# A change to a kernel

A Trainium2 kernel in Tile. Each change is traced through the code before it is run; then its result is given, and at the end why.

## The inputs

From the reference program:

~~~python
D_MODEL = 1024
BATCH = 1
SEQ = 1024
DEPTH = 2
EPS = 1e-6
GRID_W = 64
D_MIX = D_MODEL
HEAD_DIM = 64
ATT_HEADS = (D_MIX // 2) // HEAD_DIM
ATT_KV_HEADS = 2
ATT_GROUP = ATT_HEADS // ATT_KV_HEADS
ATT_WIDTH = ATT_HEADS * HEAD_DIM
KV_WIDTH = ATT_KV_HEADS * HEAD_DIM
ATT_SCALE = HEAD_DIM ** -0.5
Q_BLOCK = 128
ROPE_THETA = 10000.0
ROPE_AXIS_DIM = HEAD_DIM // 2
HGRN_WIDTH = D_MIX // 4
HGRN_DK = 64
HGRN_DV = 64
HGRN_HEADS = HGRN_WIDTH // HGRN_DV
HGRN_CHUNK = 16
CONV_WIDTH = D_MIX - ATT_WIDTH - HGRN_WIDTH
CONV_KERNEL = 31
CONV_PAD = (CONV_KERNEL - 1) // 2
D_FF = 4 * D_MODEL
IN_COLS = ATT_WIDTH + 2 * KV_WIDTH + 5 * HGRN_WIDTH + 2 * CONV_WIDTH
kernel_name = "hybrid_parallel_heads_encoder"
_drawn_inputs = setup_inputs
def setup_inputs(seed: int = 0) -> dict:
    key = jax.random.key(seed)
    ks = jax.random.split(key, 16)
    n = lambda k, shape: jax.random.normal(k, shape, jnp.float32)
    return {
        "x": n(ks[0], (BATCH, SEQ, D_MODEL)),
        "w_in": n(ks[1], (DEPTH, D_MODEL, IN_COLS)) * D_MODEL ** -0.5,
        "w_out": n(ks[2], (DEPTH, D_MIX, D_MODEL)) * D_MIX ** -0.5,
        "norm_mix": 1.0 + 0.05 * n(ks[3], (DEPTH, D_MODEL)),
        "norm_mlp": 1.0 + 0.05 * n(ks[4], (DEPTH, D_MODEL)),
        "q_norm": 1.0 + 0.05 * n(ks[5], (DEPTH, HEAD_DIM)),
        "k_norm": 1.0 + 0.05 * n(ks[6], (DEPTH, HEAD_DIM)),
        "hgrn_lb_fwd": 0.5 * n(ks[7], (DEPTH, HGRN_WIDTH)),
        "hgrn_lb_bwd": 0.5 * n(ks[8], (DEPTH, HGRN_WIDTH)),
        "hgrn_norm": 1.0 + 0.05 * n(ks[9], (DEPTH, HGRN_WIDTH)),
        "conv_w": n(ks[10], (DEPTH, CONV_KERNEL, CONV_WIDTH)) * CONV_KERNEL ** -0.5,
        "conv_b": 0.02 * n(ks[11], (DEPTH, CONV_WIDTH)),
        "conv_ln_g": 1.0 + 0.05 * n(ks[12], (DEPTH, CONV_WIDTH)),
        "conv_ln_b": 0.02 * n(ks[13], (DEPTH, CONV_WIDTH)),
        "w_mlp_in": n(ks[14], (DEPTH, D_MODEL, D_FF)) * D_MODEL ** -0.5,
        "w_mlp_out": n(ks[15], (DEPTH, D_FF, D_MODEL)) * D_FF ** -0.5,
    }
def setup_inputs(seed=0):
    import zlib
    import numpy as np
    out = dict(_drawn_inputs(seed))
    spreads = {}
    factors = {'q_norm': 8.0, 'k_norm': 8.0, 'hgrn_norm': 2.9, 'conv_b': 3.613, 'conv_ln_b': 7.071}
    for name, (base, spread) in spreads.items():
        noise = np.random.default_rng([zlib.crc32(name.encode()), seed]).standard_normal(out[name].shape)
        drawn = base * np.exp(spread * noise) if base else spread * noise
        out[name] = __import__('jax').numpy.asarray(drawn.astype(out[name].dtype))
    for name, factor in factors.items():
        out[name] = (out[name] * factor).astype(out[name].dtype)
    return out
~~~

## The kernel

This version passes the check below. Parts that the changes do not touch are left out, as marked.

~~~python
from contextlib import ExitStack
import numpy as np
import concourse.bass as bass
import concourse.tile as tile
from concourse import mybir
from concourse._compat import with_exitstack
F32 = mybir.dt.float32
F32R = mybir.dt.float32r
I32 = mybir.dt.int32
U8 = mybir.dt.uint8
AF = mybir.ActivationFunctionType
ALU = mybir.AluOpType
AX = mybir.AxisListType
P = 128
L = 1024
DM = 1024
KT = DM // P
DFF = 4096
DEPTH = 2
ZT = 20
EPS = 1e-6
CK = 31
CPAD = 15
LEVELS = (2, 4, 8, 16, 32, 64)
NPAIR = DFF // P // 2
SG = 4
ZORDER = (16, 18, 17, 19, 6, 10, 12, 14, 8, 5, 4, 0, 1, 2, 3, 7, 11, 13, 15, 9)
PAR = {}
_n = 0
for _name, _w in (
    ("nmix", 8), ("nmlp", 8), ("qn", 1), ("kn", 1), ("lbf", 2), ("lbb", 2), ("hn", 2),
    ("cw", 2 * CK), ("cb", 2), ("lg", 2), ("lb", 2),
):
    PAR[_name] = (_n, _w)
    _n += _w
NPAR = _n
@with_exitstack
def tile_hybrid_trunk(
    ctx: ExitStack,
    tc: tile.TileContext,
    xin: bass.AP,
    w_in: bass.AP,
    w_out: bass.AP,
    w1: bass.AP,
    w2: bass.AP,
    par_d: bass.AP,
    const_d: bass.AP,
    rope_d: bass.AP,
    mask_d: bass.AP,
    out: bass.AP,
):
    nc = tc.nc
    cnt = [0]
    def nm(s):
        cnt[0] += 1
        return f"{s}_{cnt[0]}"
    class Pool:
        def __init__(self, name, side="left", space=None):
            self.st = ExitStack()
            kw = {} if space is None else {"space": space}
            if space is None:
                kw["side"] = side
            self.p = self.st.enter_context(tc.tile_pool(name=nm(name), bufs=1, **kw))
        def t(self, shape, tag, bufs=1, dt=F32):
            return self.p.tile(list(shape), dt, tag=tag, name=nm(tag), bufs=bufs)
        def close(self):
            self.st.close()
    dram = Pool("dram", space=bass.MemoryType.DRAM)
    psum = Pool("psum", space=bass.MemoryType.PSUM)
    cst = Pool("cst")
    wp = Pool("wp")
    sp_ = Pool("sp")
    for p in (dram, psum, cst, wp, sp_):
        ctx.callback(p.close)
    mixd = dram.t([4, P, L], "mixd")
    xd = dram.t([KT, P, L], "xd")
    qd = dram.t([4, P, L], "qd")
    kd = dram.t([P, L], "kd")
    gd = dram.t([2, P, L], "gd")
    xmd = dram.t([KT, P, L], "xmd")
    ad = dram.t([DFF // P, P, L], "ad")
    def ps2():
        return psum.t([P, 2, 512], "S2", bufs=2)
    def psc():
        return psum.t([P, 512], "c", bufs=2)
    def pse():
        return psum.t([P, 512], "e", bufs=2)
    def tmp(shape=(P, L), dt=F32):
        return sp_.t(shape, "tmp", bufs=4, dt=dt)
    def x8(shape=(P, L), dt=F32):
        return sp_.t(shape, "x8", bufs=8, dt=dt)
    par = cst.t([P, DEPTH, NPAR], "par")
    cons = cst.t([P, 260], "cons")
    masks = cst.t([P, len(LEVELS), P], "masks", dt=U8)
    ident = cons[:, 0:128]
    hsel = cons[:, 128:130]
    ones = cons[:, 130:131]
    mean_w = cons[:, 131:132]
    same_head = cons[:, 132:260]
    def pv(l, name, i=0, w=1):
        o, n = PAR[name]
        return par[:, l, o + i : o + i + w]
    lbt = cst.t([P, DEPTH, 2, 2], "lbt")
    oml = cst.t([P, DEPTH, 2, 2], "oml")
    e_ = cst.t([P, DEPTH, 2, 2], "lbe")
    m_ = cst.t([P, 2, 2], "lbm")
    def lower_bounds():
        lbv = [
            par[:, l, PAR["lbf"][0] : PAR["lbf"][0] + 4].rearrange("p (a b) -> p a b", a=2) for l in range(DEPTH)
        ]
        nc.vector.tensor_tensor(m_, lbv[0], lbv[1], op=ALU.max)
        for l in range(DEPTH):
            nc.vector.tensor_tensor(e_[:, l], lbv[l], m_, op=ALU.subtract)
        nc.scalar.activation(e_, e_, AF.Exp)
        nc.vector.tensor_tensor(m_, e_[:, 0], e_[:, 1], op=ALU.add)
        nc.vector.reciprocal(m_, m_)
        for l in range(DEPTH):
            nc.vector.tensor_tensor(e_[:, l], e_[:, l], m_, op=ALU.mult)
        nc.vector.tensor_tensor(lbt[:, 0], e_[:, 0], e_[:, 0], op=ALU.subtract)
        nc.vector.tensor_tensor(m_, e_[:, 0], e_[:, 1], op=ALU.add)
        nc.vector.tensor_tensor(lbt[:, 1], m_, e_[:, 0], op=ALU.subtract)
        nc.vector.tensor_scalar(oml, lbt, -1.0, 1.0, op0=ALU.mult, op1=ALU.add)
    def rstd(src, n, scale):
        a = cst.t([P, 16], "nwa", bufs=2)[:, :n]
        y = cst.t([P, 16], "nwy", bufs=3)[:, :n]
        t = cst.t([P, 16], "nwt", bufs=2)[:, :n]
        nc.vector.tensor_scalar(a, src, scale, EPS, op0=ALU.mult, op1=ALU.add)
        nc.vector.tensor_scalar(y.bitcast(I32), a.bitcast(I32), -0.5, 1597463007.0, op0=ALU.mult, op1=ALU.add)
        for _ in range(3):
            nc.vector.scalar_tensor_tensor(t, y, -0.5, y, op0=ALU.mult, op1=ALU.mult)
            nc.vector.tensor_tensor(t, t, a, op=ALU.mult)
            nc.vector.scalar_tensor_tensor(y, t, 1.5, y, op0=ALU.add, op1=ALU.mult)
        return y
    def tok_sums(dst, src, rhs):
        n = rhs.shape[1]
        for tt in range(8):
            nc.tensor.matmul(
                dst[:, tt * n : (tt + 1) * n], src[:, tt * P : (tt + 1) * P], rhs, start=True, stop=True
            )
    def widen(compact, heads):
        w = tmp((P, 8, heads, P // heads))
        nc.scalar.activation(
            w,
            compact.rearrange("p (a b) -> p a b", b=heads).unsqueeze(3).to_broadcast([P, 8, heads, P // heads]),
            AF.Copy,
        )
        return w.rearrange("p a b c -> p a (b c)")
    def flip(w, half):
        b = pse()
        for q in range(4):
            nc.tensor.transpose(b[:, q * P : (q + 1) * P], w[:, half * 4 + q], ident)
        return b
    wsrc, wready = [], []
    for l in range(DEPTH):
        wsrc += [(w_in[l, c], nc.vector) for c in ZORDER]
        wsrc += [(w_out[l, j], nc.gpsimd) for j in range(KT)]
    def wnext(ahead=2):
        wahead(ahead + 1)
        return wready.pop(0)
    def wahead(n):
        while wsrc and len(wready) < n:
            wready.append(wtile(*wsrc.pop(0)))
    def wtile(src, eng):
        raw = wp.t([P, 1024], "raw", bufs=2)
        nc.sync.dma_start(raw, src)
        hi = wp.t([P, 1024], "whi", bufs=3, dt=F32R)
        lo = wp.t([P, 1024], "wlo", bufs=3, dt=F32R)
        nc.scalar.activation(hi, raw, AF.Copy)
        eng.tensor_tensor(lo, raw, hi.bitcast(F32), op=ALU.subtract)
        return hi, lo
    def split(x, hi, lo, g=None, eng=nc.vector):
        if g is None:
            nc.scalar.activation(hi, x, AF.Copy)
            eng.tensor_tensor(lo, x, hi.bitcast(F32), op=ALU.subtract)
        else:
            nc.scalar.activation(hi, x, AF.Copy, scale=g)
            nc.vector.scalar_tensor_tensor(lo, x, g, hi.bitcast(F32), op0=ALU.mult, op1=ALU.subtract)
    def dense(*a):
        drain(dense_steps(*a))
    def dense_steps(zp, whi, wlo, xs, order=range(KT)):
        order = list(order)
        for k in order:
            wh = whi[:, k * P : (k + 1) * P]
# ... lines 184 to 186 left out
            for w, xx, first, last in ((wh, xh, f, False), (wh, xl, False, False), (wl, xh, False, z)):
                for h in range(2):
                    nc.tensor.matmul(
                        zp[h] if type(zp) is list else zp[:, h, :], w, xx[:, h * 512 : (h + 1) * 512], start=first, stop=last
                    )
            yield
    def norm_stats(ssq):
        sp = pse()
        tok_sums(sp, ssq, ones)
        rc = cst.t([P, 8], "Rc", bufs=2)
        nc.vector.tensor_copy(rc, rstd(sp[:, 0:8], 8, 1.0 / DM))
        w = widen(rc, 1)
        rb = sp_.t([P, L], "Rb")
        for h in range(2):
            nc.scalar.activation(rb[:, h * 512 : (h + 1) * 512], flip(w, h), AF.Copy)
        return rc, rb
    class Norm:
        def __init__(self, gain):
            self.xs, self.gain, self.order, self.sums = [None] * KT, gain, [], 0
            self.ssq = tmp()
        def add(self, k, x, sq=True):
            xh = xsp.t([P, L], "xs", bufs=16, dt=F32R)
            xl = xsp.t([P, L], "xs", bufs=16, dt=F32R)
            split(x, xh, xl, self.gain(k))
            self.xs[k] = (xh, xl)
            self.order.append(k)
            if sq:
                self.square(x)
        def square(self, x, eng=nc.gpsimd):
            if self.sums == 0:
                nc.scalar.activation(self.ssq, x, AF.Square)
            else:
                sq = tmp()
                nc.scalar.activation(sq, x, AF.Square)
                eng.tensor_tensor(self.ssq, self.ssq, sq, op=ALU.add)
            self.sums += 1
        def done(self):
            self.rc, self.rb = norm_stats(self.ssq)
            return self.rc, self.rb
    def halves(t):
        return t[:, 0:512], t[:, 512:1024]
    def drain(gen):
        for _ in gen:
            pass
    xsp = Pool("xs")
    norm = Norm(lambda k: pv(0, "nmix", k))
    xk = [x8() for _ in range(KT)]
    for k in range(KT):
        if k < 2:
            wready.append(wtile(*wsrc.pop(0)))
            nc.sync.dma_start(*((par, par_d) if k == 0 else (cons, const_d)))
        nc.sync.dma_start(xk[k], xin[k])
        norm.add(k, xk[k], sq=False)
    for k in range(KT):
        norm.square(xk[k], nc.vector)
    lower_bounds()
    for l in range(DEPTH):
        src_d = xin if l == 0 else xd
        xs = norm.xs
        hg = Pool("hg", side="right")
        zcols = list(ZORDER)
        def norm_now(got=[]):
            if not got:
                got.append(norm.done())
            return got[0]
        def zsteps(col, then):
            assert zcols.pop(0) == col
            whi, wlo = wnext()
            if col == ZORDER[2]:
                zp = [psc(), psc()]
            else:
                zp = ps2()
            yield from dense_steps(zp, whi, wlo, xs, norm.order)
            then(zp if type(zp) is list else zp.rearrange("p a b -> p (a b)"))
            yield
        def ztile(col):
            got = []
            drain(zsteps(col, got.append))
            return got[0]
        def evac(zp, dst):
            rb = norm_now()[1]
            if type(zp) is list:
                for o, z, b in zip(halves(dst), zp, halves(rb)):
                    nc.vector.tensor_tensor(o, z, b, op=ALU.mult)
            else:
                nc.vector.tensor_tensor(dst, zp, rb, op=ALU.mult)
        us = []
        def conv_in(i):
            a, s, got = tmp(), tmp(), []
            yield from zsteps(16 + i, got.append)
            for k, _ in enumerate(zsteps(18 + i, got.append)):
                if k == (4 if l == 0 else 0):
                    norm_now()
                yield
            evac(got[0], a)
            evac(got[1], s)
            nc.scalar.activation(s, s, AF.Sigmoid)
            u = x8()
            nc.gpsimd.tensor_tensor(u, a, s, op=ALU.mult)
            us.append(u)
        def conv(i):
            u = us[i]
            y = x8()
            wof = PAR["cw"][0] + i * CK
            nc.vector.tensor_scalar(
                y, u, par[:, l, wof + CPAD : wof + CPAD + 1], pv(l, "cb", i), op0=ALU.mult, op1=ALU.add
            )
            for tap in range(CK):
# ... lines 295 to 301 left out
                )
                yield
            ys.append(y)
        def conv_all():
            yield from conv(0)
            yield from conv(1)
            yield from conv_tail(ys)
        ys = []
        def conv_tail(ys):
            both = tmp()
            nc.gpsimd.tensor_tensor(both, ys[0], ys[1], op=ALU.add)
            yield
            sp = pse()
            tok_sums(sp, both, mean_w)
# ... lines 316 to 318 left out
            for h in range(2):
                b = flip(w, h)
                for y in ys:
                    sl = y[:, h * 512 : (h + 1) * 512]
                    nc.vector.tensor_tensor(sl, sl, b, op=ALU.subtract)
            sq = []
            for y in ys:
                q = tmp()
                nc.scalar.activation(q, y, AF.Square)
                sq.append(q)
            nc.gpsimd.tensor_tensor(sq[0], sq[0], sq[1], op=ALU.add)
            yield
            sp = pse()
            tok_sums(sp, sq[0], mean_w)
# ... lines 333 to 338 left out
            for i, y in enumerate(ys):
                s = tmp()
                nc.gpsimd.tensor_scalar(y, y, pv(l, "lg", i), pv(l, "lb", i), op0=ALU.mult, op1=ALU.add)
                nc.scalar.activation(s, y, AF.Sigmoid)
                nc.gpsimd.tensor_tensor(s, s, y, op=ALU.mult)
                nc.sync.dma_start(mixd[2 + i], s)
        class Hgrn:
            def __init__(self, ls, mid=lambda: None):
                self.ls = ls
                X = self.X = hg.t([P, 4, L], "X")
                T = self.T = hg.t([P, 2, L], "T")
# ... lines 350 to 415 left out
            def scores(self, lev):
                X = self.X
# ... lines 418 to 448 left out
            def core(self):
# ... lines 450 to 482 left out
                for d in range(2):
                    U = pse()
# ... lines 485 to 536 left out
                for h in range(2):
                    sl = o[:, h * 512 : (h + 1) * 512]
                    nc.vector.tensor_tensor(sl, sl, flip(w, h), op=ALU.mult)
                nc.sync.dma_start(mixd[ls], o)
                yield
        drain(conv_in(0))
        drain(conv_in(1))
        cg = conv_all()
        rc, rb = norm_now()
        if l == 0:
            mraw = x8((P, len(LEVELS), P))
            nc.sync.dma_start(mraw, mask_d)
            nc.vector.tensor_copy(masks, mraw)
        h0 = Hgrn(0)
        ropeC = x8()
        ropeS = x8()
        nc.sync.dma_start(ropeC, rope_d[0])
        nc.sync.dma_start(ropeS, rope_d[1])
        swap = [(i + 16) % 32 for i in range(32)]
        def rope(x):
            sh = tmp()
            nc.vector.stream_shuffle(sh, x, swap)
            nc.gpsimd.tensor_tensor(x, x, ropeC, op=ALU.mult)
            nc.vector.tensor_tensor(sh, sh, ropeS, op=ALU.mult)
            nc.vector.tensor_tensor(x, x, sh, op=ALU.add)
        VS = []
        def vpart(zp):
            v = tmp()
            evac(zp, v)
            yield
            VS[:] = [x8((P, 8, P), dt=F32R) for _ in range(2)]
            for hf in range(2):
                vp = pse()
# ... lines 570 to 573 left out
                for g in range(2):
                    hi = VS[g][:, hf * 4 : hf * 4 + 4, 0:64]
                    nc.scalar.activation(hi, vp[:, :, 64 * g : 64 * g + 64], AF.Copy)
                    nc.vector.tensor_tensor(
                        VS[g][:, hf * 4 : hf * 4 + 4, 64:128], vp[:, :, 64 * g : 64 * g + 64], hi.bitcast(F32),
                        op=ALU.subtract,
                    )
        def kpart(zp):
            kz = tmp()
            evac(zp, kz)
            sq = tmp()
            nc.scalar.activation(sq, kz, AF.Square)
            yield
            sp = pse()
            tok_sums(sp, sq, hsel)
            krw = widen(rstd(sp[:, 0:16], 16, 1.0 / 64), 2)
            nc.gpsimd.tensor_scalar(kz, kz, pv(l, "kn"), 0.0, op0=ALU.mult, op1=ALU.add)
            rope(kz)
            for h in range(2):
                sl = kz[:, h * 512 : (h + 1) * 512]
                nc.vector.tensor_tensor(sl, sl, flip(krw, h), op=ALU.mult)
            nc.sync.dma_start(kd, kz)
        r2 = cst.t([P, 8], "r2")
        nc.vector.tensor_tensor(r2, rc, rc, op=ALU.mult)
        nqc = cst.t([P, 4, 16], "nqc")
        def qpart(zp, j):
            qz = tmp()
            sq = tmp()
            nc.scalar.activation(sq, zp, AF.Square)
            nc.scalar.activation(qz, zp, AF.Copy, scale=pv(l, "qn"))
            yield
            sp = pse()
            tok_sums(sp, sq, hsel)
# ... lines 607 to 615 left out
            rope(qz)
            nc.sync.dma_start(qd[j], qz)
        def qkv():
            rest = []
            def start(part):
                rest.append(part)
                next(part)
            for col, part in [(5, vpart), (4, kpart)] + [(j, lambda zp, j=j: qpart(zp, j)) for j in range(4)]:
                for k, _ in enumerate(zsteps(col, lambda zp: start(part(zp)))):
                    if k == 2 and rest:
                        drain(rest.pop(0))
                    yield
            drain(rest.pop(0))
        qg = qkv()
# ... lines 630 to 632 left out
        drain(qg)
        while not ys[1:]:
            next(cg)
        KH, KL = [], []
        def keys(g):
            kk = tmp()
            nc.sync.dma_start(kk[0:64], kd[64 * g : 64 * g + 64])
            nc.sync.dma_start(kk[64:128], kd[64 * g : 64 * g + 64])
            kh = x8(dt=F32R)
            kl = x8(dt=F32R)
            split(kk, kh, kl)
            KH.append(kh)
            KL.append(kl)
        units = [(h, half, qt) for h in range(8) for half in range(2) for qt in range(4)]
        QSs, Ps, PTs, mrs = {}, {}, {}, {}
        def att_query(hf):
            h, half, _ = units[hf * 4]
            j, hh = h // 2, h % 2
            qq, QS = halves(x8()) if hf == 0 else (tmp((P, 512)), None)
            for r in range(2):
                nc.sync.dma_start(
                    qq[64 * r : 64 * r + 64], qd[j, 64 * hh : 64 * hh + 64, half * 512 : half * 512 + 512]
                )
            QS = ap_.t([P, 512], "QS", bufs=2, dt=F32R) if QS is None else QS.bitcast(F32R)
            nc.scalar.activation(QS, qq, AF.Copy)
            eng = nc.gpsimd if hf > 1 else nc.vector
            eng.tensor_tensor(QS[64:128], qq[64:128], QS[64:128].bitcast(F32), op=ALU.subtract)
            QSs[hf] = QS
        def att_scores(u):
            h, half, qt = units[u]
            j, hh, g = h // 2, h % 2, h // 4
            S = ps2()
            qs = QSs[u // 4][:, qt * P : (qt + 1) * P]
            for kk, first in ((KH[g], True), (KL[g], False)):
                for hb in range(2):
                    nc.tensor.matmul(
                        S[:, hb, :], qs, kk[:, hb * 512 : (hb + 1) * 512], start=first, stop=not first
                    )
            mx = cst.t([P, 4], "mx", bufs=4)
            ci = (half * 4 + qt) * 2 + hh
            if u == 0:
                Pt = x8((P, 2, 512))
            elif u == 1:
                Pt = hg.t([P, 2, 512], "m4", bufs=5)
            else:
# ... lines 678 to 682 left out
            nc.vector.reciprocal(mx[:, 3:4], mx[:, 2:3])
            nc.gpsimd.tensor_scalar(Pt, Pt, mx[:, 3:4], 0.0, op0=ALU.mult, op1=ALU.add)
            Ps[u] = Pt
        att_query(0)
# ... lines 687 to 693 left out
        def att_flip(u, hb):
# ... lines 695 to 703 left out
            lo = pl[:, :, (u % 2) * P : (u % 2 + 1) * P]
            src = t.rearrange("p (a b) -> p a b", a=4)
            nc.scalar.activation(hi, src, AF.Copy)
            nc.vector.tensor_tensor(lo, src, hi.bitcast(F32), op=ALU.subtract)
        PVs = {}
        def att_values(pr, hb):
            h, half, _ = units[pr * 2]
            j, hh, g = h // 2, h % 2, h // 4
            if j not in mrs:
                mrs[j] = x8()
            if pr % 2 == 0 and hb == 0:
                PVs[0] = pse()
            pvp = PVs[0]
            cs = slice((pr % 2) * 256, (pr % 2) * 256 + 256)
            n = 0
            for kb in range(4):
                for pt in PTs[(pr, hb)]:
                    nc.tensor.matmul(
                        pvp[:, cs], VS[g][:, hb * 4 + kb, :], pt[:, kb, :],
                        start=hb == 0 and n == 0, stop=hb == 1 and n == 7,
                    )
                    n += 1
            if pr % 2 == 1 and hb == 1:
                rows = slice(64 * hh, 64 * hh + 64)
                ot = tmp((P, 2, 512))
                nc.scalar.activation(ot[rows, 0], pvp[64:128], AF.Copy)
                nc.scalar.activation(ot[rows, 1], pvp[0:64], AF.Copy)
                nc.gpsimd.tensor_tensor(
                    mrs[j][rows, half * 512 : half * 512 + 512], ot[rows, 0], ot[rows, 1], op=ALU.add
                )
        mixs = [None] * KT
        def mix_split(k, raw, pool, tag, bufs, eng=nc.vector):
            mh = pool.t([P, L], tag, bufs=bufs, dt=F32R)
            ml = pool.t([P, L], tag, bufs=bufs, dt=F32R)
            split(raw, mh, ml, eng=eng)
            mixs[k] = (mh, ml)
        NU = len(units)
        mxp = None
        todo = [6, 7, 4, 5]
        for u in range(NU):
            if u % 4 == 0 and u + 4 < NU:
                att_query(u // 4 + 1)
            if u + 2 < NU:
# ... lines 747 to 750 left out
            att_flip(u, 1)
            if gen is not None and u % 2 == 0:
                try:
                    next(gen)
                except StopIteration:
                    gen = None
                    hg.close()
                    mxp = Pool("mx", side="right")
            if mxp is not None:
                if todo:
                    k = todo.pop(0)
                    mr = tmp()
                    nc.sync.dma_start(mr, mixd[(k - 4) % 4])
                    mix_split(k, mr, mxp, "mx", 12)
                for j in (0, 1):
                    if u >= 16 * j + 18 and mixs[j] is None:
                        mix_split(j, mrs[j], mxp, "mx", 12)
        att_values(NU // 2 - 1, 0)
        att_values(NU // 2 - 1, 1)
        ap_.close()
        xsp = Pool("xs")
        for j in (2, 3):
            mix_split(j, mrs[j], xsp, "xs", 16, nc.vector)
        xT = []
        norm = Norm(lambda k: None)
        for j in range(KT):
            xt = tmp()
            nc.sync.dma_start(xt, src_d[j])
            whi, wlo = wnext(min(2, KT - 1 - j))
            zp = ps2()
            dense(zp, whi, wlo, mixs, (6, 7, 4, 5, 0, 1, 2, 3))
            nc.vector.tensor_tensor(xt, xt, zp.rearrange("p a b -> p (a b)"), op=ALU.add)
            nc.sync.dma_start(xmd[j], xt)
            norm.square(xt, nc.vector if j == KT - 1 else nc.gpsimd)
            xT.append(x8())
            nc.scalar.activation(xT[j], xt, AF.Copy, scale=pv(l, "nmlp", j))
        mxp.close()
        mtp = Pool("mt", side="right")
        xs = norm.xs
        last_l = l == DEPTH - 1
        def m_t():
            return mtp.t([P, L], "m", bufs=14)
        def b_t():
            return xsp.t([P, L], "xs", bufs=16)
        def parts(src, box):
            hi, lo = halves(box.bitcast(F32R))
            a = nc.scalar.activation(hi, src, AF.Copy)
            v = nc.vector.tensor_tensor(lo, src, hi.bitcast(F32), op=ALU.subtract)
            if chain is not None:
                for e, i in zip("av", (a, v)):
                    if e in chain:
                        tc.add_manual_dep(i.ins, chain[e].name, mybir.DependencyInfo(
                            mybir.DependencyClass.NoSync, mybir.DependencyReason.DATA), reason="order")
                    chain[e] = i.ins
            return hi, lo
        chain = {}
        def add(dst, a, b):
            nc.gpsimd.tensor_tensor(dst, a, b, op=ALU.add)
        def sub(dst, a, b):
            nc.gpsimd.tensor_tensor(dst, a, b, op=ALU.subtract)
        PASSES = ((0, 0), (0, 1), (1, 0))
        R4 = range(4)
        def unit(kh, n, kt):
            return xT[4 * kh + kt][:, n * 512 : (n + 1) * 512]
        BC, B = {}, {}
        def x_parts(name):
            if name == "M1":
                B[1] = [unit(0, 0, kt) for kt in R4]
                BC[name] = [parts(B[1][kt], b_t()) for kt in R4]
                B[2] = [unit(0, 1, kt) for kt in R4]
            elif name == "M2":
                B[3] = [unit(1, 0, kt) for kt in R4]
                BC[name] = [parts(B[3][kt], b_t()) for kt in R4]
                B[4] = [unit(1, 1, kt) for kt in R4]
            elif name == "M5":
                BC[name] = []
                for kt in R4:
                    nc.vector.tensor_tensor(B[1][kt], B[2][kt], B[1][kt], op=ALU.subtract)
                    BC[name].append(parts(B[1][kt], b_t()))
            elif name == "M3":
                BC[name] = [parts(B[4][kt], m_t()) for kt in R4]
            elif name == "M6":
                for kt in R4:
                    sub(B[2][kt], B[4][kt], B[2][kt])
                    nc.vector.tensor_tensor(B[4][kt], B[4][kt], B[1][kt], op=ALU.subtract)
                BC[name] = [parts(B[4][kt], m_t()) for kt in R4]
            elif name == "M4":
                for kt in R4:
                    sub(B[3][kt], B[3][kt], B[4][kt])
                BC[name] = [parts(B[3][kt], m_t()) for kt in R4]
            else:
                BC[name] = [parts(B[2][kt], m_t() if kt < 2 else b_t()) for kt in R4]
        wflip = [0]
        def w_box():
            wflip[0] += 1
            return wp.t([P, 1024], "whi" if wflip[0] % 2 else "wlo", bufs=3)
        raws, S, WC = {}, {}, {}
        def load_pair(p):
            raws[p] = []
            for i in range(2):
                t = wp.t([P, 1024], "raw", bufs=2) if p % 2 == 0 else b_t()
                nc.sync.dma_start(t, w1[l, 2 * p + i])
                raws[p].append(t)
        def spare(p):
            return tmp() if p % 2 == 0 else x8()
        def w_parts(p, name):
            (a11, a12), (a21, a22) = halves(raws[p][0]), halves(raws[p][1])
            if name == "M1":
                S[p] = halves(spare(p))
                add(S[p][0], a21, a22)
                src = a11
            elif name == "M2":
                src = a12
            elif name == "M5":
                sub(a11, S[p][0], a11)
                src = S[p][0]
            elif name == "M3":
                sub(a12, a12, a11)
                src = a12
            elif name == "M6":
                sub(a21, a22, a11)
                src = a11
            else:
                src = a22 if name == "M4" else a21
            WC[p, name] = parts(src, w_box())
        st = {}
        def product(p, name):
            d = st.setdefault(p, {})
            if name in ("M1", "M5"):
                d["P" if name == "M1" else "R"] = psc() if name == "M1" else pse()
            elif name == "M2":
                d["Q"], d["S"] = (lambda t: (t[:, 0, :], t[:, 1, :]))(ps2())
            bank = d[{"M1": "P", "M6": "P", "M7": "P", "M2": "Q", "M4": "S", "M5": "R", "M3": "R"}[name]]
            w = WC.pop((p, name))
            n = 0
            for kt in R4:
                for i, j in PASSES:
                    nc.tensor.matmul(
                        bank, w[i][:, kt * P : (kt + 1) * P], BC[name][kt][j],
                        start=n == 0 and name not in ("M6", "M7", "M3"), stop=n == 11,
                        skip_group_check=True,
                    )
                    n += 1
            def join(m, h, a, b):
                o = d["o"][m][:, h * 512 : (h + 1) * 512]
                nc.vector.tensor_tensor(o, a, b, op=ALU.add)
                nc.vector.scalar_tensor_tensor(
                    o, o, 0.0, rb[:, h * 512 : (h + 1) * 512], op0=ALU.max, op1=ALU.mult
                )
                nc.scalar.activation(o, o, AF.Square)
            if name == "M1":
                d["m1"], d["r5"] = halves(spare(p))
                nc.scalar.activation(d["m1"], bank, AF.Copy)
            elif name == "M2":
                d["o"] = [spare(p), spare(p)]
                join(0, 0, bank, d["m1"])
            elif name == "M5":
                nc.scalar.activation(d["r5"], bank, AF.Copy)
            elif name == "M3":
                nc.scalar.activation(d["m1"], bank, AF.Copy)
            elif name == "M6":
                join(0, 1, bank, d["m1"])
                nc.sync.dma_start(ad[2 * p], d["o"][0])
            elif name == "M7":
                nc.scalar.activation(S[p][1], bank, AF.Copy)
                join(1, 1, bank, d["r5"])
                join(1, 0, d["S"], S[p][1])
                nc.sync.dma_start(ad[2 * p + 1], d["o"][1])
        seq = [(p, n) for p in range(NPAIR) for n in ("M1", "M5", "M2", "M3", "M6", "M4", "M7")]
        WT, AT, ST, CB = {}, {}, {}, {}
        NAMES = ("M1", "M2", "M5", "M3", "M6", "M7", "M4")
        def load2(sg, i):
            for q in range(SG):
                f = 2 * (sg * SG + q) + i
                early = i == 0 and q < 2
                t = x8() if early else m_t()
                nc.sync.dma_start(t, w2[l, f])
                a = x8() if early or i == 1 else m_t()
                nc.sync.dma_start(a, ad[f])
                WT[q, i], AT[q, i] = t, a
        AHEAD = 4
        nload, nsplit = 0, 0
        for k, (p, name) in enumerate(seq):
            while nload < NPAIR and nload <= max(1, p + 1):
                load_pair(nload)
                nload += 1
            while nsplit < len(seq) and nsplit <= k + AHEAD:
                if seq[nsplit][1] not in BC:
                    x_parts(seq[nsplit][1])
                w_parts(*seq[nsplit])
                nsplit += 1
            product(p, name)
            if k == 1:
                rc, rb = norm.done()
            if k == 7 - AHEAD:
                chain = None
            if k == len(seq) - 10:
                load2(0, 0)
        if not last_l:
            norm = Norm(lambda k: pv(l + 1, "nmix", k))
        xT = []
        def reload(ks):
            for k in ks:
                xT.append(b_t() if k < 4 else m_t())
                nc.sync.dma_start(xT[k], xmd[k])
        reload(range(6))
        def parts2(sg, name, q):
            if q == 0 and (name == "M2" or name == "M1" and sg > 0):
                load2(sg, 0 if name == "M1" else 1)
                if sg == 0:
                    reload(range(6, KT))
            def tsub(dst, x, y):
                (nc.vector if sg == 0 else nc.gpsimd).tensor_tensor(dst, x, y, op=ALU.subtract)
            w0, a0 = (halves(t[q, 0]) for t in (WT, AT))
            a11, a21 = w0
            b11, b12 = a0
            if name == "M1":
                src = (a11, b11)
            else:
                a12, a22 = halves(WT[q, 1])
                b21, b22 = halves(AT[q, 1])
            if name == "M2":
                s, t = ST[q] = halves(tmp())
                add(s, a21, a22)
                src = (a12, b21)
            elif name == "M5":
                tsub(b11, b12, b11)
                sub(a11, ST[q][0], a11)
                src = (ST[q][0], b11)
            elif name == "M3":
                sub(a12, a12, a11)
                tsub(ST[q][1], b22, b11)
                src = (a12, b22)
            elif name == "M6":
                sub(a21, a22, a11)
                tsub(b12, b22, b12)
                src = (a11, ST[q][1])
            elif name == "M7":
                tsub(b21, b21, ST[q][1])
                src = (a21, b12)
            elif name == "M4":
                src = (a22, b21)
            if q < 3:
                boxes = b_t(), b_t()
            else:
                boxes = wp.t([P, 1024], "whi", bufs=3), wp.t([P, 1024], "wlo", bufs=3)
            CB[sg, name, q] = [parts(x, box) for x, box in zip(src, boxes)]
        stages = [(sg, n) for sg in range(DFF // P // 2 // SG) for n in NAMES]
        bank = {}
        TARGET = {
            "M1": ((0, 0),), "M2": ((0, 0),), "M6": ((0, 1),), "M4": ((1, 0),), "M7": ((1, 0), (1, 1)),
            "M5": ((1, 1),), "M3": ((0, 1),),
        }
        nparts = 0
        for k, (sg, name) in enumerate(stages):
            final = sg == stages[-1][0]
            if name == "M1":
                two = [ps2(), ps2()]
                bank["P"] = [two[dt % 2][:, dt // 2, :] for dt in R4]
            elif name in ("M2", "M4", "M5"):
                bank["Q"] = [psc() if dt % 2 else pse() for dt in R4]
            banks = bank["P" if name in ("M1", "M6", "M7") else "Q"]
            if final and name == "M4":
                wahead(2)
            for dt in R4:
                while nparts < min(4 * len(stages), 4 * k + dt + 6):
                    parts2(*stages[nparts // 4], nparts % 4)
                    nparts += 1
                n = 0
                for q in range(SG):
                    w, a = CB[sg, name, q]
                    for i, j in PASSES:
                        nc.tensor.matmul(
                            banks[dt], w[i][:, dt * P : (dt + 1) * P], a[j],
                            start=n == 0 and name not in ("M6", "M7", "M3"), stop=n == 3 * SG - 1,
                            skip_group_check=True,
                        )
                        n += 1
                for m, h in TARGET[name]:
                    x = xT[4 * m + dt]
                    sl = x[:, h * 512 : (h + 1) * 512]
                    nc.vector.tensor_tensor(sl, sl, banks[dt], op=ALU.add)
                if final and last_l and name == "M7":
                    nc.sync.dma_start(out[4 + dt, :, 512:1024], xT[4 + dt][:, 512:1024])
                if final and name in ("M6", "M4"):
                    j = dt + (4 if name == "M4" else 0)
                    if last_l:
                        cols = slice(0, 1024 if name == "M6" else 512)
                        nc.sync.dma_start(out[j, :, cols], xT[j][:, cols])
                    else:
                        norm.add(j, xT[j])
                        nc.sync.dma_start(xd[j], xT[j])
        mtp.close()
    xsp.close()
def host_layout(inputs):
    f = lambda n: np.asarray(inputs[n])
    c = np.ascontiguousarray
    x = c(f("x").reshape(L, DM).T).reshape(KT, P, L)
    w_in = c(f("w_in").reshape(DEPTH, KT, P, ZT, P).transpose(0, 3, 2, 1, 4)).reshape(DEPTH, ZT, P, DM)
    w_out = c(f("w_out").reshape(DEPTH, KT, P, KT, P).transpose(0, 3, 2, 1, 4)).reshape(DEPTH, KT, P, DM)
    w1 = c(f("w_mlp_in").reshape(DEPTH, KT, P, DFF // P, P).transpose(0, 3, 2, 1, 4)).reshape(DEPTH, DFF // P, P, DM)
    w2 = c(f("w_mlp_out").reshape(DEPTH, DFF // P, P, DM))
    par = np.zeros((P, DEPTH, NPAR), np.float32)
    def put(name, a):
        o, w = PAR[name]
        par[:, :, o : o + w] = a.reshape(P, DEPTH, w)
# ... lines 1057 to 1092 left out
    return {
        "x_t": x, "w_in_t": w_in, "w_out_t": w_out, "w1_t": w1, "w2_t": w2,
        "par_t": par, "cons_t": cons, "rope_t": rope, "masks_t": masks,
    }
def kernel(**inputs):
    import concourse.bacc as _bacc
    from concourse.bass_utils import run_bass_kernel_spmd as _run
    nc = _bacc.Bacc("TRN2", target_bir_lowering=False, num_devices=1)
    arrays = host_layout(inputs)
    args = [
        nc.dram_tensor(n, a.shape, mybir.dt.from_np(a.dtype), kind="ExternalInput").ap()
        for n, a in arrays.items()
    ]
    o = nc.dram_tensor("out_t", (KT, P, L), F32, kind="ExternalOutput").ap()
# ... lines 1107 to 1112 left out
~~~

## The check

Each version is built for the chip and then run in the instruction-level simulator with its race detector on. The run must end, and the outputs must be finite and agree with the reference within bounds. A version can fail by a data race, a semaphore race, a deadlock, NaN or inf, wrong values, a read of memory that it has not written, or a refusal by the build. The simulator fills memory that was never written with NaN and refuses most reads of bytes that still belong to an earlier tile. Tile gives a tile its slot at its first write; tiles of one tag take their slots in the order in which the code first writes them, while other ready work may be reordered; a deadlock over slots is found when the kernel is built.

## Change 1, to the kernel above

~~~diff
--- before.py
+++ after.py
@@ -24,6 +24,7 @@
 LEVELS = (2, 4, 8, 16, 32, 64)
 NPAIR = DFF // P // 2
 SG = 4
+NAMES = ("M1", "M2", "M5", "M3", "M6", "M7", "M4")
 ZORDER = (16, 18, 17, 19, 6, 10, 12, 14, 8, 5, 4, 0, 1, 2, 3, 7, 11, 13, 15, 9)
 PAR = {}
 _n = 0
@@ -78,7 +79,7 @@
     kd = dram.t([P, L], "kd")
     gd = dram.t([2, P, L], "gd")
     xmd = dram.t([KT, P, L], "xmd")
-    ad = dram.t([DFF // P, P, L], "ad")
+    ad = dram.t([DFF // P // 2, 7, P, 512], "ad")
     def ps2():
         return psum.t([P, 2, 512], "S2", bufs=2)
     def psc():
@@ -809,6 +810,20 @@
         def sub(dst, a, b):
             nc.gpsimd.tensor_tensor(dst, a, b, op=ALU.subtract)
         PASSES = ((0, 0), (0, 1), (1, 0))
+        def store_halves(p, names, t):
+            for n, h in zip(names, halves(t)):
+                nc.sync.dma_start(ad[p, NAMES.index(n)], h)
+        def side(p, o, c, d):
+            (b11, b12), (b21, b22) = halves(o[0]), halves(o[1])
+            (t1, t2), (t3, t4) = halves(c), halves(d)
+            nc.sync.dma_start(ad[p, NAMES.index("M1")], b11)
+            store_halves(p, ("M2", "M3"), o[1])
+            nc.gpsimd.tensor_tensor(t1, b12, b11, op=ALU.subtract)
+            nc.gpsimd.tensor_tensor(t2, b22, t1, op=ALU.subtract)
+            store_halves(p, ("M5", "M6"), c)
+            nc.gpsimd.tensor_tensor(t4, b21, t2, op=ALU.subtract)
+            nc.gpsimd.tensor_tensor(t3, b22, b12, op=ALU.subtract)
+            store_halves(p, ("M7", "M4"), d)
         R4 = range(4)
         def unit(kh, n, kt):
             return xT[4 * kh + kt][:, n * 512 : (n + 1) * 512]
@@ -910,24 +925,27 @@
                 nc.scalar.activation(d["m1"], bank, AF.Copy)
             elif name == "M6":
                 join(0, 1, bank, d["m1"])
-                nc.sync.dma_start(ad[2 * p], d["o"][0])
             elif name == "M7":
                 nc.scalar.activation(S[p][1], bank, AF.Copy)
                 join(1, 1, bank, d["r5"])
                 join(1, 0, d["S"], S[p][1])
-                nc.sync.dma_start(ad[2 * p + 1], d["o"][1])
+                side(p, d["o"], x8(), x8())
         seq = [(p, n) for p in range(NPAIR) for n in ("M1", "M5", "M2", "M3", "M6", "M4", "M7")]
-        WT, AT, ST, CB = {}, {}, {}, {}
-        NAMES = ("M1", "M2", "M5", "M3", "M6", "M7", "M4")
+        WT, AS, ST, CB = {}, {}, {}, {}
         def load2(sg, i):
             for q in range(SG):
-                f = 2 * (sg * SG + q) + i
-                early = i == 0 and q < 2
-                t = x8() if early else m_t()
-                nc.sync.dma_start(t, w2[l, f])
-                a = x8() if early or i == 1 else m_t()
-                nc.sync.dma_start(a, ad[f])
-                WT[q, i], AT[q, i] = t, a
+                t = b_t() if sg == 0 and i == 0 else m_t()
+                nc.sync.dma_start(t, w2[l, 2 * (sg * SG + q) + i])
+                WT[q, i] = t
+        def load_a(sg, name):
+            for h in range(2):
+                t = b_t() if sg == 0 and name == "M1" else m_t()
+                q = sg * SG + 2 * h
+                nc.sync.dma_start(
+                    t.rearrange("p (q t) -> p q t", q=2),
+                    ad[q : q + 2, NAMES.index(name)].rearrange("q p t -> p q t"),
+                )
+                yield from halves(t)
         AHEAD = 4
         nload, nsplit = 0, 0
         for k, (p, name) in enumerate(seq):
@@ -946,55 +964,52 @@
                 chain = None
             if k == len(seq) - 10:
                 load2(0, 0)
+                AS[0, "M1"] = list(load_a(0, "M1"))
         if not last_l:
             norm = Norm(lambda k: pv(l + 1, "nmix", k))
         xT = []
         def reload(ks):
             for k in ks:
-                xT.append(b_t() if k < 4 else m_t())
+                xT.append(b_t())
                 nc.sync.dma_start(xT[k], xmd[k])
-        reload(range(6))
+        reload(range(KT))
         def parts2(sg, name, q):
             if q == 0 and (name == "M2" or name == "M1" and sg > 0):
                 load2(sg, 0 if name == "M1" else 1)
-                if sg == 0:
-                    reload(range(6, KT))
-            def tsub(dst, x, y):
-                (nc.vector if sg == 0 else nc.gpsimd).tensor_tensor(dst, x, y, op=ALU.subtract)
-            w0, a0 = (halves(t[q, 0]) for t in (WT, AT))
-            a11, a21 = w0
-            b11, b12 = a0
+            if q == 0:
+                for n in (name, NAMES[(NAMES.index(name) + 1) % 7]):
+                    g = sg + (n == "M1" and name == "M4")
+                    if (g, n) not in AS and g < DFF // P // 2 // SG:
+                        AS[g, n] = list(load_a(g, n))
+            a11, a21 = halves(WT[q, 0])
+            if name != "M1":
+                a12, a22 = halves(WT[q, 1])
             if name == "M1":
-                src = (a11, b11)
-            else:
-                a12, a22 = halves(WT[q, 1])
-                b21, b22 = halves(AT[q, 1])
-            if name == "M2":
-                s, t = ST[q] = halves(tmp())
-                add(s, a21, a22)
-                src = (a12, b21)
+                src = a11
+            elif name == "M2":
+                ST[q] = tmp((P, 512))
+                add(ST[q], a21, a22)
+                src = a12
             elif name == "M5":
-                tsub(b11, b12, b11)
-                sub(a11, ST[q][0], a11)
-                src = (ST[q][0], b11)
+                sub(a11, ST[q], a11)
+                src = ST[q]
             elif name == "M3":
                 sub(a12, a12, a11)
-                tsub(ST[q][1], b22, b11)
-                src = (a12, b22)
+                src = a12
             elif name == "M6":
                 sub(a21, a22, a11)
-                tsub(b12, b22, b12)
-                src = (a11, ST[q][1])
+                src = a11
             elif name == "M7":
-                tsub(b21, b21, ST[q][1])
-                src = (a21, b12)
-            elif name == "M4":
-                src = (a22, b21)
-            if q < 3:
+                src = a21
+            else:
+                src = a22
+            if q == 0:
+                boxes = x8(), x8()
+            elif q < 3:
                 boxes = b_t(), b_t()
             else:
                 boxes = wp.t([P, 1024], "whi", bufs=3), wp.t([P, 1024], "wlo", bufs=3)
-            CB[sg, name, q] = [parts(x, box) for x, box in zip(src, boxes)]
+            CB[sg, name, q] = [parts(x, box) for x, box in zip((src, AS[sg, name][q]), boxes)]
         stages = [(sg, n) for sg in range(DFF // P // 2 // SG) for n in NAMES]
         bank = {}
         TARGET = {
~~~

### Trace

1. The diff, hunk by hunk:
   - `NAMES` moves to module level, unchanged.
   - `ad` goes from `[32, P, L]` to `[16, 7, P, 512]` in DRAM.
   - `store_halves` and `side` are new: GpSimd subtracts into two tiles `c`, `d`, plus DMAs into `ad`.
   - `product`: the two `ad` stores become `side(p, d["o"], x8(), x8())`, two more tiles of tag `x8` per pair.
   - `load2` loads only `w2`, into `b_t()` (tag `xs`) for sg 0, i 0, else `m_t()`. `load_a` loads one operand for two pairs per tile.
   - `AS[0, "M1"]` is loaded at k = 102.
   - `reload` puts all eight `xT` tiles in `b_t()`. Before, `xT[0..3]` were in `xs` and `xT[4..7]` in `m`.
   - `parts2` loses its B-side subtractions; boxes are `x8` for q 0, `b_t` for q 1 and 2, `whi`/`wlo` for q 3.

2. Do the stored operands match the ones computed before? Before: M5 used b12−b11, M6 used b22−(b12−b11), M7 used b22−b12, M4 used b21 minus M6's operand. `side` computes t1 = b12−b11, t2 = b22−t1, t4 = b21−t2 and t3 = b22−b12, and stores `("M5","M6")` from `c` and `("M7","M4")` from `d`. M1, M2 and M3 get b11, b21, b22. All seven agree. Weight operands are also unchanged.

3. Are shapes and indices right? `ad[q : q + 2, i]` is [2, 128, 512], rearranged to [128, 2, 512], which matches `t` viewed as `p q t`. For sg = 3, h = 1, q is 14 and the slice ends at 16, the bound. Each tile yields two halves, so `AS[sg, name][q]` is pair 4·sg + q. For M4 at sg 3, g = 4 fails `g < 4`, so nothing is read out of range.

4. Are the new instructions legal? The GpSimd subtractions in `side` read `o` and `c` and write `c` and `d`, all SBUF; the Trainium skill's PSUM page forbids GpSimd only PSUM operands. All operands are fp32 and 512 wide. DMA stays between SBUF and DRAM.

5. Is each `ad` read preceded by its write? `load_a(0, "M1")` is coded after product 102 (pair 14). It reads pairs 0 to 3, whose `side` calls are at k = 6, 13, 20, 27. The later groups are loaded after the whole first loop. Tile tracks the DRAM tile's read-after-write. No gap.

6. Do the extra `x8` tiles block in the first phase? Tag order is S[1] at k = 3, c0 and d0 at 6, m1/r5 of pair 1 at 7, two `o` at 9, c1 and d1 at 13: eight. The original eight `xT` tiles are read last by the `x_parts` of k ≤ 2, with no need of these slots. S[3] comes at k = 17, after c0 and d0 can drain through their DMAs. A middle odd pair holds six of its own and can take the previous pair's two. This closes.

7. `xs` at the phase change: 14 boxes of `BC` plus two raws for pair 15 fill 16. The six new loads (four `w2`, two `AS`) and eight reloads wait for products 105 to 111, none of which needs a new `xs` tile. They proceed.

8. `xs` at stage (0, M1): eight `xT`, four `WT`, two `AS` make 14; q = 1's boxes make 16. The q = 2 first box takes the first `AS` tile's slot, freed after q = 0 and 1 are split. Can the second box get one? The other `AS` tile is its own source. The q = 1 boxes free once their matmuls for all four dt have run; those go to four different banks and are ready, so they may be scheduled ahead of dt 0, q 2. It is tight but has an exit through reordering.

9. `m` tag: at most four `WT` of each i plus six of `AS`, 14 slots, with the older loads freed by splits coded earlier. Closes.

10. The last group of layer 0: `norm.add(j, xT[j])` runs in the final M6 (j 0 to 3) and M4 (j 4 to 7). It allocates two tiles with `xsp.t([P, L], "xs", bufs=16, dt=F32R)`, the same pool and tag as `b_t()`. Sixteen tiles are needed for j 0 to 7 and they live into layer 1. Do sources and results fit in 16 slots?
    - M6: after j = 2 there are six results, `xT[3..7]` and four M7 boxes, 15 in all. j = 3's `xh` makes 16. Its `xl` waits for M7's matmuls to release their boxes, and those need nothing from j = 3. It proceeds.
    - Then eight results, `xT[4..7]` and four M4 boxes make 16. M4's matmuls finish and free four.
    - j = 4: 12 + 2 = 14, then `xT[4]` leaves, 13. j = 5: 15, then 14. j = 6: 16, then 15: fourteen results plus `xT[7]`.
    - j = 7: `xh` takes slot 16. `xl` is first written by `nc.vector.scalar_tensor_tensor(lo, x, g, hi.bitcast(F32), ...)` with `x` = `xT[7]`, and no slot is free.

11. Can anything free a slot for that `xl`? `xT[7]` itself cannot leave, since this very instruction reads it. Each earlier result is read in layer 1 by every column: `dense_steps(zp, whi, wlo, xs, norm.order)` for all 20 of `ZORDER`. Finishing a column needs k = 7's pair, which includes the missing `xl`. Running the other k of all columns early is stopped by three `whi`/`wlo` slots and a handful of PSUM slots, which release only when columns finish. Box and load tiles are already gone. So 17 live tiles compete for 16 slots, whatever the schedule.

12. Did the earlier version have this? `xT[4..7]` were then in `m`, so j = 7's source was outside `xs` and the sixteen results fitted exactly. The line `xT.append(b_t())` for all k removes that. Some lines of `dense_steps` are left out, but its matmuls printed here use `xh` and `xl` of each k, which suffices.

13. Weighing: values, shapes, engines and DRAM order hold; step 8 is tight but resolvable. Step 10 is a cycle over slots on every schedule: `xl` of j = 7 waits for a slot that only its own completion can free. The forecast is a deadlock over tag `xs`, found when the kernel is built.

Verdict before the run: it deadlocks (chance of passing: 4 in 100).

### Result

The version deadlocked.

~~~text
DeadlockException: Deadlock detected!
Tile raw_1725_10672 (needed by I-10673, InstDMACopy from kernel.py::166) is waiting for a slot of tag 'raw' of pool 'wp_4' (bufs=2); all of that tag's slots are held by raw_1704_10570, raw_1707_10576.
Tile xs_1324_8167 (needed by I-8170, InstActivation from kernel.py::798) is waiting for a slot of tag 'xs' of pool 'xs_919' (bufs=16); all of that tag's slots are held by xs_1285_7939, xs_1286_7941, xs_1287_7943, xs_1288_7945, xs_1290_7949, xs_1307_8132, xs_1308_8134, xs_1309_8136, xs_1310_8138, xs_1311_8140, xs_1312_8142, xs_1313_8144, xs_1314_8146, xs_1321_8160, xs_1322_8161, xs_1323_8166.
Tile e_1363_8373 (needed by I-8384, InstMatmult from kernel.py::1038) is waiting for a slot of tag 'e' of pool 'psum_2' (bufs=2); all of that tag's slots are held by e_1349_8285, e_1351_8287.
Tile c_1364_8374 (needed by I-8404, InstMatmult from kernel.py::1038) is waiting for a slot of tag 'c' of pool 'psum_2' (bufs=2); all of that tag's slots are held by c_1350_8286, c_1352_8288.
Tile whi_1371_8418 (needed by I-8420, InstActivation from kernel.py::798) is waiting for a slot of tag 'whi' of pool 'wp_4' (bufs=3); all of that tag's slots are held by whi_1325_8172, whi_1343_8242, whi_1357_8330.
Tile wlo_1372_8419 (needed by I-8422, InstActivation from kernel.py::798) is waiting for a slot of tag 'wlo' of pool 'wp_4' (bufs=3); all of that tag's slots are held by wlo_1326_8173, wlo_1344_8243, wlo_1358_8331.
Tile x8_1385_8525 (needed by I-8527, InstActivation from kernel.py::798) is waiting for a slot of tag 'x8' of pool 'sp_5' (bufs=8); all of that tag's slots are held by x8_1319_8154, x8_1320_8155, x8_1347_8266, x8_1348_8267, x8_1361_8354, x8_1362_8355, x8_1375_8442, x8_1376_8443.
[cut]
~~~

## Trying a fix

The `xs` line belongs to layer 0's first stage, step 8, not step 10. By tile numbers its 16 holders are four `WT` (1285 to 1288), the second `AS` tile (1290), eight `xT` (1307 to 1314), q = 1's boxes (1321, 1322) and q = 2's first box (1323). `xs_1324`, q = 2's second box, needs a seventeenth. It reads 1290; every dt's sum needs it. Step 8's exit did not come: M1's q = 0 boxes `x8_1319` and `x8_1320` are still held. The shown e, c, whi, wlo and x8 waits are later stages; the message is cut. `xT.append(b_t())` for all eight set it off. A repair must free slots here and for step 10's seventeenth tile; moving `xT[4..7]` back to `m` does both.

~~~diff
--- before.py
+++ after.py
@@ -971,5 +971,5 @@
         def reload(ks):
             for k in ks:
-                xT.append(b_t())
+                xT.append(b_t() if k < 4 else m_t())
                 nc.sync.dma_start(xT[k], xmd[k])
         reload(range(KT))
~~~

Stage (0, M1) now needs four `xT`, four `WT`, two `AS` and four boxes: 14 of 16 in `xs`. At the end of layer 0 the sixteen results fit, since the source of j = 7 lies in `m`. The risk moves to `m`: four `xT`, eight `WT` and two `AS` fill 14, so each prefetched `AS` waits for splits of the current stage, which do not need it. A fault hidden behind this one remains possible. Chance of passing: 84 in 100.

The patched version passed the check.

The run confirms that returning `xT[4..7]` to `m` cures the deadlock and that layer 0's last group builds too; step 10's shortage was not run by itself, and the patched version was not run on a chip. It gives up only that move. "so each prefetched `AS` waits" is false for sg 0: `m` then holds four `xT`, four `WT` and two `AS`, ten of 14. In later groups it is also false for the operands of M1 and M2, whose loads need no split of the stage that prefetches them. No other place needs mending.

## Why change 1 failed

The message gives the rule: a first write waits for a slot of its tag. A slot that comes free only through matmuls running ahead of a stalled sum cannot be counted on. Before the change `w2` and `ad` loads used `x8` and `m`, and only `xT[0..3]` lay in `xs`.

On a chip. The build stops while the instructions are being ordered, so no program exists and nothing reaches a chip.

The trace in hindsight. The verdict was right, but the event was another: steps 10 and 11 place the deadlock at the last `norm.add`, and the message places it at stage (0, M1), whose tiles step 8 had counted.

Step 8 is false where it says "It is tight but has an exit through reordering", and step 13's "tight but resolvable" repeats it. That closure rested on a guess about the scheduler. Some of M2's matmuls did run ahead, since by allocation order its q = 0 boxes had left `x8`, yet M1's boxes stayed held; why, the message does not say.

The count in steps 10 to 12 holds on the printed lines, but no run reached that second deadlock. In the patched version the source of j = 7 is in `m`, so the sixteen results fit.

To carry over. When a change moves long-lived tiles onto a tag shared with staging boxes, count the tag's live tiles at every stage that uses them together. If a slot can come free only by later matmuls running ahead of a stalled one, do not count it as free.
